# A change to a kernel

A Trainium2 kernel in Tile. Each change is traced through the code before it is run; then its result is given, and at the end why.

## The inputs

From the reference program:

~~~python
D_MODEL = 1024
BATCH = 1
SEQ = 128
DEPTH = 2
DEC_BATCH = 1
DEC_SEQ = 1024
PAST_LEN = 256
GRID_W = 64
ROPE_THETA = 10000.0
NORM_EPS = 1e-6
Q_BLOCK = 128
D_MIX = D_MODEL
BRANCH = D_MIX // 4
HEAD_DIM = 64
GQA_HEADS = BRANCH // HEAD_DIM
GQA_KV_HEADS = GQA_HEADS // 2
GLA_HEADS = 4
GLA_DV = BRANCH // GLA_HEADS
GLA_DK = GLA_DV // 2
GLA_LR = 16
GLA_TAU = 16.0
GLA_CHUNK = 64
MLA_HEADS = 4
MLA_V = BRANCH // MLA_HEADS
MLA_NOPE = 64
MLA_ROPE = 32
MLA_Q_RANK = 3 * D_MODEL // 16
MLA_KV_RANK = D_MODEL // 8
SSD_HEADS = 4
SSD_HEAD_DIM = BRANCH // SSD_HEADS
SSD_GROUPS = 2
SSD_STATE = 64
SSD_CONV = 5
SSD_CHUNK = 64
SSD_CONV_CH = BRANCH + 2 * SSD_GROUPS * SSD_STATE
PROJ_SIZES = (
    GQA_HEADS * HEAD_DIM, GQA_KV_HEADS * HEAD_DIM, GQA_KV_HEADS * HEAD_DIM, BRANCH,
    GLA_HEADS * GLA_DK, GLA_HEADS * GLA_DK, GLA_HEADS * GLA_DV, 2 * GLA_LR, BRANCH,
    MLA_Q_RANK, MLA_KV_RANK, MLA_ROPE, BRANCH,
    BRANCH, SSD_CONV_CH, 2 * SSD_HEADS,
)
~~~

The reference program's inputs, by name, type and shape:

~~~text
x_prompt: float32 [1, 128, 1024]
x_sample: float32 [1, 1024, 1024]
c: float32 [1, 1024]
cache_gqa_k: float32 [1, 2, 256, 2, 64]
cache_gqa_v: float32 [1, 2, 256, 2, 64]
cache_mla_ckv: float32 [1, 2, 256, 128]
cache_mla_krope: float32 [1, 2, 256, 32]
state_gla: float32 [1, 2, 2, 4, 32, 64]
state_ssd: float32 [1, 2, 2, 4, 64, 64]
c_ctx: float32 [1024]
w_ada: float32 [2, 1024, 3072]
b_ada: float32 [2, 3072]
norm_pre: float32 [2, 1024]
norm_post: float32 [2, 1024]
w_in: float32 [2, 1024, 2952]
w_out: float32 [2, 1024, 1024]
gqa_q_norm: float32 [2, 64]
gqa_k_norm: float32 [2, 64]
gla_w_gate: float32 [2, 2, 16, 128]
gla_b_gate: float32 [2, 2, 128]
gla_norm: float32 [2, 64]
mla_q_norm: float32 [2, 192]
mla_kv_norm: float32 [2, 128]
mla_w_uq: float32 [2, 192, 384]
mla_w_ukv: float32 [2, 128, 512]
ssd_conv_w: float32 [2, 5, 512]
ssd_conv_b: float32 [2, 512]
ssd_dt_bias: float32 [2, 2, 4]
ssd_a_log: float32 [2, 2, 4]
ssd_d: float32 [2, 4]
ssd_norm: float32 [2, 256]
~~~

## The kernel

This version passes the check below. Parts that the changes do not touch are left out, as marked.

~~~python
from contextlib import ExitStack
from itertools import chain, zip_longest
import concourse.bass as bass
import concourse.tile as tile
from concourse import mybir
from concourse._compat import with_exitstack
F32 = mybir.dt.float32
F32R = mybir.dt.float32r
I32 = mybir.dt.int32
AF = mybir.ActivationFunctionType
ALU = mybir.AluOpType
AX = mybir.AxisListType
PSUM = bass.MemoryType.PSUM
DRAM = bass.MemoryType.DRAM
L = 2
D = 1024
KD = 8
T = 9
TOK = T * 128
KT = 11
KEYS = KT * 128
WO_AT, WO_N = 5, 5
STEPS = (13, 19, 13, 25, 22, 20, 19, 0)
EPS = 1e-6
G_XBC, G_SM, G_LV, G_QK, G_GQA, G_MLA, G_MG = 0, 512, 808, 1320, 1832, 2344, 2696
PROJ = 2952
@with_exitstack
def hybrid_trunk_kernel(ctx: ExitStack, tc: tile.TileContext, a):
    nc = tc.nc
    pe, dve, act, pool, sp = nc.tensor, nc.vector, nc.scalar, nc.gpsimd, nc.sync
    const = ctx.enter_context(tc.tile_pool(name="const", bufs=1))
    vec = ctx.enter_context(tc.tile_pool(name="vec", bufs=1))
    dram = ctx.enter_context(tc.tile_pool(name="dram", bufs=1, space=DRAM))
    ps = ctx.enter_context(tc.tile_pool(name="ps", bufs=1, space=PSUM))
    def psA(name="psA"):
        return ps.tile([128, 512], F32, name=name, tag="A", bufs=2)
    def psB(name="psB"):
        return ps.tile([128, 512], F32, name=name, tag="B", bufs=2)
    def psC(name="psC"):
        return ps.tile([128, 512], F32, name=name, tag="C", bufs=1)
    def psD(name="psD"):
        return ps.tile([128, 512], F32, name=name, tag="D", bufs=3)
    flip = [0]
    def psAB(name="psP"):
        flip[0] ^= 1
        return psA(name) if flip[0] else psB(name)
    cc = const.tile([128, KD, 2], F32, name="cc")
    sp.dma_start(out=cc, in_=a["cc"])
    th0 = const.tile([128, KD, 2], F32, name="th0")
# ... lines 50 to 52 left out
    cch = const.tile([128, KD, 4], F32R, name="cch")
    dve.tensor_copy(cch[:, :, 0:2], cc)
    dve.tensor_tensor(out=cch[:, :, 2:4], in0=cc, in1=cch[:, :, 0:2], op=ALU.subtract)
    sel = const.tile([4, 2], F32, name="sel")
    sp.dma_start(out=sel, in_=a["sel"])
    mhalf = const.tile([128, 8], F32, name="mhalf")
    pool.memset(mhalf, -0.5)
    zero = const.tile([128, 1], F32, name="zero")
    pool.memset(zero, 0.0)
    pick = const.tile([128, 2, 2], F32, name="pick")
# ... lines 63 to 65 left out
    ident = const.tile([128, 128], F32, name="ident")
    identr = const.tile([128, 128], F32R, name="identr")
    tri = const.tile([128, 3, 128], F32, name="tri")
    TRI_F, TRI_B, ONES = (tri[:, i, :] for i in range(3))
    mask = tri.bitcast(I32)
    gcum = const.tile([128, 2, 131], F32, name="gcum")
    strict = const.tile([128, 2, 128], F32R, name="strict")
    bm = const.tile([128, 256], F32, name="bm")
    hm = const.tile([128, 4], F32, name="hm")
    def load_constants(pl):
        dve.tensor_copy(identr, ident)
        for x, name in ((tri, "tri"), (gcum, "gcum"), (bm, "bm"), (hm, "hm")):
            sp.dma_start(out=x, in_=a[name])
        st = pl.tile([128, 2, 128], F32, name="st")
        sp.dma_start(out=st, in_=a["strict"])
        dve.tensor_copy(strict, st)
    def scratch(name, shape):
        return dram.tile(shape, F32, name=name)
    def rstd(rs, ss, n, c):
        pool.tensor_scalar(out=rs, in0=ss, scalar1=1.0 / n, scalar2=EPS, op0=ALU.mult, op1=ALU.add)
        pool.tensor_tensor(out=rs, in0=rs, in1=mhalf[:, 0:c], op=ALU.pow)
    def bcast_row(dst, src):
        sp.dma_start(out=dst, in_=src.partition_broadcast(128))
    def ada_cols(p, k0, n, part, ac, sc, l):
        x = (ac if part == 1 else sc)[:, k0:k0 + n, :]
        bc = vec.tile([128, 2, KD], F32, name="bc", tag="bc", bufs=2)
        sp.dma_start(out=bc, in_=a["b_col"][l])
        dve.tensor_tensor(out=x, in0=p[:, 0:2 * n].rearrange("p (k r) -> p k r", r=2),
                          in1=bc[:, part, k0:k0 + n].unsqueeze(2).to_broadcast([128, n, 2]), op=ALU.add)
        if part == 1:
            np_c = vec.tile([128, KD], F32, name="np_c", tag="np_c", bufs=2)
            sp.dma_start(out=np_c, in_=a["norm_pre"][l])
            dve.scalar_tensor_tensor(out=x, in0=x, scalar=1.0, in1=np_c[:, k0:k0 + n].unsqueeze(2).to_broadcast([128, n, 2]),
                                     op0=ALU.add, op1=ALU.mult)
    def ada0(wpool, ac, sc, between):
        for n, (part, half) in enumerate(((1, 0), (0, 0), (1, 1), (0, 1))):
            o = part * D + half * 512
            p = psAB("ada")
            for k in range(KD):
                st = wpool.tile([128, 512], F32, name="ast", tag="ast", bufs=11)
                load = sp.dma_start(out=st, in_=a["w_ada"][0, k * 128:(k + 1) * 128, o:o + 512])
                hi = wpool.tile([128, 512], F32R, name="ahi", tag="ahi", bufs=4)
                act.copy(hi, st)
                lo = wpool.tile([128, 512], F32R, name="alo", tag="alo", bufs=4)
                (pool if k % 4 == 3 else dve).tensor_tensor(out=lo, in0=st, in1=hi, op=ALU.subtract)
                ada_rows(p, k, hi, lo)
            mod = wpool.tile([4, 512], F32, name="mod", tag="mod", bufs=2)
# ... lines 113 to 117 left out
    def ada_rows(p, k, hi, lo):
        pe.matmul(p[0:4, :], lhsT=cch[:, k, :], rhs=hi, start=(k == 0), stop=False, skip_group_check=True)
        pe.matmul(p[0:2, :], lhsT=cch[:, k, 0:2], rhs=lo, start=False, stop=(k == KD - 1), skip_group_check=True)
    def ada_put(mod, half, part, ac, sc, l):
        p = psD("adaT")
        for k in range(4):
            pe.matmul(p[:, 2 * k:2 * k + 2], lhsT=mod[:, k * 128:(k + 1) * 128], rhs=sel, start=(k == 0), stop=(k == 3),
                      skip_group_check=True)
        ada_cols(p, half * 4, 4, part, ac, sc, l)
    def ada_steps(l, parts, wpool, ac, sc, d_gate):
        for part, half in parts:
            o = part * D + half * 512
            acc = wpool.tile([128, 2, 512], F32, name="acc", tag="acc", bufs=1)
            for k in range(KD):
                st = wpool.tile([128, 512], F32, name="ast", tag="ast", bufs=2)
                sp.dma_start(out=st, in_=a["w_ada"][l, k * 128:(k + 1) * 128, o:o + 512])
                for r in range(2):
# ... lines 135 to 137 left out
                    elif r and part == 2:
                        pr = wpool.tile([128, 512], F32, name="pr", tag="pr", bufs=1)
# ... lines 140 to 145 left out
            if part == 2:
                gr = wpool.tile([2, 512], F32, name="gr", tag="gr", bufs=1)
# ... lines 148 to 159 left out
    PARTS = [(p, h) for p in (1, 0, 2) for h in range(2)]
    def mod_tiles(l):
        return (vec.tile([128, KD, 2], F32, name="ac", bufs=2), vec.tile([128, KD, 2], F32, name="sc", bufs=2),
                scratch(f"d_gate{l}", [2, D]))
    def make_xh(xt, xh, wk):
        ss = wk.tile([128, 1], F32, name="ss", tag="ss", bufs=2)
        rs = wk.tile([128, 1], F32, name="rs", tag="rs", bufs=2)
        act.activation(out=xh, in_=xt, func=AF.Square, accum_out=ss)
        rstd(rs, ss, D, 1)
        dve.tensor_scalar(out=xh, in0=xt, scalar1=rs, scalar2=None, op0=ALU.mult)
        return xh
    def make_h(l, xh, t, ac, sc, hh, hl, wk, hb):
        r = 0 if t == 0 else 1
        h32 = wk.tile([128, KD, 128], F32, name="h32", tag="h32", bufs=hb)
# ... lines 174 to 190 left out
    def load_w(src, n, wpool, tag="w", bufs=None):
        bufs = bufs or WB[0]
        st = wpool.tile([128, 512], F32, name=f"{tag}st", tag=f"{tag}st", bufs=WB[1] if tag == "w" else 2)
        loads.append(sp.dma_start(out=st[:, 0:n], in_=src).ins)
        hi = wpool.tile([128, 512], F32R, name=f"{tag}hi", tag=f"{tag}hi", bufs=bufs)
        dve.tensor_copy(hi[:, 0:n], st[:, 0:n])
        lo = wpool.tile([128, 512], F32R, name=f"{tag}lo", tag=f"{tag}lo", bufs=bufs)
        eng = pool if tag == "w" and WB[2] else dve
        WB[2] = WB[2] if WB[2] > 1 else 1 - WB[2]
        eng.tensor_tensor(out=lo[:, 0:n], in0=st[:, 0:n], in1=hi[:, 0:n], op=ALU.subtract)
        return hi, lo
    def mm3(p, pairs, first=True, last=True):
        n = len(pairs)
        for i, (lt, rh) in enumerate(pairs):
            pe.matmul(p, lhsT=lt, rhs=rh, start=(first and i == 0), stop=(last and i == n - 1))
    def proj_tok(l, hh, hl, wpool, off, n, consume, rows=iter(())):
        ws = [load_w(a["w_in"][l, k * 128:(k + 1) * 128, off:off + n], n, wpool) for k in range(KD)]
        next(rows, None)
        next(rows, None)
        for t in range(T):
            next(rows, None)
            p = psAB()
            s = slice(t * 128, (t + 1) * 128)
            pairs = [(k, x, i) for k in range(KD) for x, i in ((hh, 0), (hh, 1), (hl, 0))]
            if t < 2:
                pairs.sort(key=lambda z: z[1] is hl)
            pairs = [(x[:, k, s], ws[k][i][:, 0:n]) for k, x, i in pairs]
            mm3(p[:, 0:n], pairs)
            consume(t, p)
            for _ in range(2 - t % 2):
                next(steps_[0], None)
    def proj_T(l, hh, hl, wpool, off, nct, consume, after=None):
# ... lines 223 to 240 left out
    WB = [10, 3, 2]
    def x_rows(l, t):
        if l:
            return d_x[t * 128:(t + 1) * 128, :]
        return a["x_prompt"] if t == 0 else a["x_sample"][(t - 1) * 128:t * 128, :]
    SIDES = ("right", "left")
    hTp = ctx.enter_context(ExitStack())
    def open_h(l):
        p = hTp.enter_context(tc.tile_pool(name="hT", bufs=1, side=SIDES[0], reuse_waits="tile"))
        return (p.tile([128, KD, TOK], F32R, name="hh"), p.tile([128, KD, TOK], F32R, name="hl"))
# ... lines 251 to 254 left out
    wk0 = st0.enter_context(tc.tile_pool(name="wk0", bufs=1, side=SIDES[1], reuse_waits="tile"))
    def x_hat(t):
        xt = wk0.tile([128, D], F32, name="xt", tag="xt", bufs=2)
        sp.dma_start(out=xt, in_=x_rows(0, t))
        return make_xh(xt, wk0.tile([128, D], F32, name="xh", tag="xh", bufs=4), wk0)
    def open_first(l, st):
        return st.enter_context(tc.tile_pool(name=f"f{l}", bufs=1, side=SIDES[1], reuse_waits="tile"))
    xhs = {}
    fp = open_first(0, st0)
    with tc.tile_pool(name="wa", bufs=1, side=SIDES[1], reuse_waits="tile") as wa0:
        def between():
            sp.dma_start(out=ident, in_=a["ident"])
            xhs[0] = x_hat(0)
        ada_load = ada0(wa0, *mods[0][0:2], between)
    def first_rows():
        for t in range(T):
            for i in range(t, min(t + 3, T)):
                if i not in xhs:
                    xhs[i] = x_hat(i)
            make_h(0, xhs.pop(t), t, mods[0][0], mods[0][1], hh, hl, wk0, 2)
            yield
    below = ()
    for l in range(L):
# ... lines 278 to 284 left out
        d_gt = scratch(f"d_gt{l}", [4, 128, TOK])
# ... lines 286 to 289 left out
        hgn = vec.tile([128, 256], F32, name="hgn")
# ... lines 291 to 295 left out
        else:
            WB[:] = (8, 4, 1)
            wp = st1.enter_context(tc.tile_pool(name=f"w{l}", bufs=1, side=sd, reuse_waits="tile"))
        def cons_lv(t, p):
            vt = qk.tile([128, 768], F32, name="vv", tag=("QA0", "QB0")[t % 2]) if l else fp.tile([128, 768], F32, name="vv", tag="vv", bufs=2)
            vv, th = vt[:, 0:512], vt[:, 512:768]
            act.copy(vv[:, 0:256], p[:, 0:256])
            act.activation(out=th, in_=p[:, 256:512], func=AF.Tanh, scale=0.5)
            dve.scalar_tensor_tensor(out=th, in0=th, scalar=1.0, in1=p[:, 256:512], op0=ALU.add, op1=ALU.mult)
            pool.tensor_tensor(out=vv[:, 256:512], in0=th, in1=hgn, op=ALU.mult)
            sp.dma_start(out=d_tok[t, :, 0:512], in_=vv)
        with tc.issue_after(ada_load) if l == 0 else ExitStack():
            proj_tok(l, hh, hl, wp if l else fp, G_LV, 512, cons_lv, first_rows() if l == 0 else iter(()))
        with tc.issue_after(loads[-1]):
            if l == 0:
                load_constants(fp)
            g6 = vec.tile([128, 384], F32, name="g6")
            bcast_row(g6, a["g6"][l])
            gq = vec.tile([128, 192], F32, name="gq")
            bcast_row(gq, a["mla_q_norm"][l])
            gkv = vec.tile([128, 128], F32, name="gkv")
            bcast_row(gkv, a["mla_kv_norm"][l])
            dvec = vec.tile([128, 256], F32, name="dvec")
            bcast_row(dvec, a["ssd_d"][l])
            sng = vec.tile([128, 256], F32, name="sng")
            bcast_row(sng, a["ssd_norm"][l])
            dtb = vec.tile([128, 8], F32, name="dtb")
            bcast_row(dtb, a["dt_bias"][l])
            nea = vec.tile([128, 8], F32, name="nea")
# ... lines 325 to 327 left out
            cw = vec.tile([128, 4, 6], F32, name="cw")
            sp.dma_start(out=cw, in_=a["conv"][l])
            dve.tensor_scalar(out=cw, in0=cw, scalar1=0.5, scalar2=None, op0=ALU.mult)
            wg = vec.tile([33, 256], F32, name="wg")
# ... lines 332 to 335 left out
        lp = lps.enter_context(tc.tile_pool(name=f"lp{l}", bufs=1, side=op, reuse_waits="tile"))
        qT = lp.tile([128, 2, TOK], F32, name="qT")
        kT = lp.tile([128, KEYS], F32, name="kT")
        vg = lp.tile([128, KT, 128], F32, name="vg")
        qn = lp.tile([128, 2, TOK], F32, name="qn")
        qr = lp.tile([128, TOK], F32, name="qr")
        ckh = lp.tile([128, KEYS], F32R, name="ckh")
        ckl = lp.tile([128, KEYS], F32R, name="ckl")
        krt = lp.tile([128, KT, 32], F32, name="krt")
        dtv = lp.tile([128, T, 8], F32, name="dtv")
        av = lp.tile([128, T, 8], F32, name="av")
        avh = lp.tile([128, T, 8], F32R, name="avh")
        avl = lp.tile([128, T, 8], F32R, name="avl")
        ec = lp.tile([128, 216], F32, name="ec")
        wdt = lp.tile([128, 2, T, 4], F32, name="wdt")
        WB[:] = (8, 2, 2) if l + 1 < L else (8, 4, 2)
        with st1:
            if l + 1 < L:
                wp = st1.enter_context(tc.tile_pool(name=f"w{l}", bufs=1, side=sd, reuse_waits="tile"))
                mods[l + 1] = mod_tiles(l + 1)
                wa = st1.enter_context(tc.tile_pool(name=f"was{l}", bufs=1, side=sd, reuse_waits="tile"))
                steps_[0] = chain(ada_steps(l, PARTS[4:6] if l == 0 else (), wa, *mods[l]), ada_steps(l + 1, PARTS, wa, *mods[l + 1]))
            wks = ExitStack()
            wk = wks.enter_context(tc.tile_pool(name=f"wka{l}", bufs=1, side=sd, reuse_waits="tile"))
            lgl = wk.tile([128, T, 32], F32, name="lgl")
            def cons_sm(t, p):
                th = wk.tile([128, 256], F32, name="th", tag="th", bufs=2)
                act.activation(out=th, in_=p[:, 0:256], func=AF.Tanh, scale=0.5)
                dve.scalar_tensor_tensor(out=th, in0=th, scalar=1.0, in1=p[:, 0:256], op0=ALU.add, op1=ALU.mult)
                sp.dma_start(out=d_sz[t], in_=th)
                act.copy(lgl[:, t, :], p[:, 256:288])
                dve.tensor_tensor(out=dtv[:, t, :], in0=p[:, 288:296], in1=dtb, op=ALU.add)
            proj_tok(l, hh, hl, wp, G_SM, 296, cons_sm)
            def sm(name):
                return wk.tile([128, T, 8], F32, name=name)
# ... lines 371 to 398 left out
            glT = wk.tile([33, TOK], F32, name="glT")
# ... lines 400 to 405 left out
            for t0, n in ((0, 2), (2, 2), (4, 2), (6, 2), (8, 1)):
# ... lines 407 to 412 left out
                lx = wk.tile([128, 512], F32, name="lx", tag="lx", bufs=1)
                le = wk.tile([128, 512], F32, name="le", tag="le", bufs=1)
# ... lines 415 to 421 left out
            def gate_out(dst, ch, p):
                g = wk.tile([128, 384], F32, name="gg", tag="gg", bufs=2)
                act.activation(out=g, in_=p[:, 0:384], func=AF.Tanh, scale=0.5)
                dve.scalar_tensor_tensor(out=g, in0=g, scalar=1.0, in1=p[:, 0:384], op0=ALU.add, op1=ALU.mult)
                sp.dma_start(out=dst[:, ch * 384:(ch + 1) * 384], in_=g)
            proj_T(l, hh, hl, wp, G_MG, 2, lambda ct, ch, p: gate_out(d_gt[2 + ct], ch, p))
            wks.close()
            with tc.tile_pool(name=f"cv{l}", bufs=1, side=sd, reuse_waits="tile") as cv:
                xp = {}
                def cons_xbc(ct, ch, p):
                    if ch == 0:
                        x = xp[ct] = cv.tile([128, 1160], F32, name="xpad", tag="xpad", bufs=2)
                        pool.memset(x[:, 0:2], 0.0)
                        pool.memset(x[:, 130:134], 0.0)
                        pool.memset(x[:, 1158:1160], 0.0)
                        act.copy(x[:, 2:130], p[:, 0:128])
                        act.copy(x[:, 134:390], p[:, 128:384])
                    else:
                        act.copy(xp[ct][:, 6 + ch * 384:6 + (ch + 1) * 384], p[:, 0:384])
                def after_xbc(ct):
                    x = xp.pop(ct)
                    y = cv.tile([128, 1156], F32, name="yc", tag="yc", bufs=2)
# ... lines 444 to 453 left out
                    if ct < 3:
                        for t0, n in ((0, 3), (3, 3), (6, 3)):
# ... lines 456 to 460 left out
                            xs = cv.tile([128, 3, 128], F32, name="xs", tag="xs", bufs=2)
# ... lines 462 to 464 left out
            wk = wks.enter_context(tc.tile_pool(name=f"wkb{l}", bufs=1, side=sd, reuse_waits="tile"))
            def cons_gqa(t, p):
                kt = 0 if t == 0 else t + 2
                ropes = wk.tile([128, 192], F32, name="ropes", tag="ropes", bufs=2)
                sp.dma_start(out=ropes, in_=a["rope"][t * 128:(t + 1) * 128, :])
                act.copy(vg[:, kt, :], p[:, 384:512])
                sq = wk.tile([128, 384], F32, name="sq", tag="sq", bufs=2)
                act.activation(out=sq, in_=p[:, 0:384], func=AF.Square)
                ss = wk.tile([128, 6], F32, name="ss6", tag="ss6", bufs=2)
                dve.tensor_reduce(out=ss, in_=sq.rearrange("p (h d) -> p h d", d=64), axis=AX.X, op=ALU.add)
                rstd(ss, ss, 64, 6)
                z = wk.tile([128, 384], F32, name="z", tag="z", bufs=2)
                dve.tensor_tensor(out=z.rearrange("p (h d) -> p h d", d=64), in0=p[:, 0:384].rearrange("p (h d) -> p h d", d=64),
                                  in1=ss.unsqueeze(2).to_broadcast([128, 6, 64]), op=ALU.mult)
                pool.tensor_tensor(out=z, in0=z, in1=g6, op=ALU.mult)
                if t == 0:
                    act.dma_start(out=a["o_gqa_k"][l], in_=z[:, 256:384])
                    act.dma_start(out=a["o_gqa_v"][l], in_=vg[:, 0, :])
                r = wk.tile([128, 384], F32, name="r", tag="r", bufs=2)
# ... lines 484 to 497 left out
                act.copy(qT[:, :, t * 128:(t + 1) * 128], tp[:, 0:256].rearrange("p (a b) -> p a b", b=128))
                act.copy(kT[:, kt * 128:(kt + 1) * 128], tp[:, 256:384])
            proj_tok(l, hh, hl, wp, G_GQA, 512, cons_gqa)
            ck = wk.tile([128, 2, 128], F32, name="ck", tag="z", bufs=2)
            sp.dma_start(out=ck, in_=a["cache_k"][l].rearrange("(t p) c -> p t c", p=128))
            sp.dma_start(out=vg[:, 1:3, :], in_=a["cache_v"][l].rearrange("(t p) c -> p t c", p=128))
# ... lines 504 to 507 left out
            c1h = wk.tile([128, TOK], F32R, name="c1h")
            c1l = wk.tile([128, TOK], F32R, name="c1l")
            c2s = wk.tile([128, TOK], F32R, name="c2s")
            def cons_mla(t, p):
                kt = 0 if t == 0 else t + 2
                ropes = wk.tile([128, 192], F32, name="ropes", tag="ropes", bufs=2)
                sp.dma_start(out=ropes, in_=a["rope"][t * 128:(t + 1) * 128, :])
                z = wk.tile([128, 384], F32, name="z", tag="z", bufs=2)
                ss = wk.tile([128, 6], F32, name="ss6", tag="ss6", bufs=2)
# ... lines 517 to 527 left out
                r = wk.tile([128, 384], F32, name="r", tag="r", bufs=2)
# ... lines 529 to 548 left out
            cc2 = wk.tile([128, 2, 128], F32, name="ck", tag="z", bufs=2)
# ... lines 550 to 557 left out
            u2h = wp.tile([128, 512], F32R, name="whi", tag="whi", bufs=WB[0])
            u2 = wp.tile([128, 512], F32, name="wst", tag="wst", bufs=WB[1])
# ... lines 560 to 562 left out
            u2l = wp.tile([128, 512], F32R, name="wlo", tag="wlo", bufs=WB[0])
            pool.tensor_tensor(out=u2l[0:64, :], in0=u2[0:64, :], in1=u2h[0:64, :], op=ALU.subtract)
            for ch in range(3):
                s = slice(ch * 384, (ch + 1) * 384)
                rc = wk.tile([128, 384], F32, name="rc", tag="sq", bufs=2)
                sp.dma_start(out=rc, in_=a["ropeT"][0, :, s])
                rn = wk.tile([128, 384], F32, name="rn", tag="r", bufs=2)
                sp.dma_start(out=rn, in_=a["ropeT"][1, :, s])
                for ct in range(4):
# ... lines 572 to 579 left out
                    else:
                        z = wk.tile([128, 384], F32, name="z", tag="z", bufs=2)
# ... lines 582 to 585 left out
            KA, KB, QA, QB = [], [], [], []
            def qk_tiles(pl, i):
                KA.append(pl.tile([128, KEYS], F32R, name=f"KA{i}"))
                KB.append(pl.tile([98, KEYS], F32R, name=f"KB{i}"))
                QA.append(pl.tile([128, TOK], F32R, name=f"QA{i}"))
                QB.append(pl.tile([98, TOK], F32R, name=f"QB{i}"))
            qk = st2.enter_context(tc.tile_pool(name=f"qk{l}", bufs=1, side=op, reuse_waits="tile"))
            qk_tiles(qk, 0)
            mxp = st2.enter_context(tc.tile_pool(name=f"mxp{l}", bufs=1, side=op, reuse_waits="tile"))
            state = {}
            def maxima(sets, mpass, mr, psX=psA):
                qb = sets[3]
                mx = mxp.tile([128, T, 3], F32, name="mx", tag="mx", bufs=2)
                lt_m, rh_m = mpass
                for t in range(T):
# ... lines 601 to 611 left out
                    nm = mxp.tile([128, 4], F32, name="nm", tag="nm", bufs=2)
# ... lines 613 to 616 left out
                    m = mxp.tile([128, 4, 2], F32R, name="m", tag="m", bufs=2)
# ... lines 618 to 625 left out
            KC = [slice(o, o + 352) for o in range(0, KEYS, 352)]
            QC = [slice(o, o + 384) for o in range(0, TOK, 384)]
            def both(xs, ys):
                for _ in zip_longest(xs, ys):
                    yield
            def prep_gqa(h):
                kv = h // 2
                ka, kb, qa, qb = sets = KA[kv], KB[kv], QA[h % 2], QB[h % 2]
                r = slice(kv * 64, kv * 64 + 64)
                r2 = slice(64 - kv * 64, 128 - kv * 64)
                rq = slice((h % 2) * 64, (h % 2) * 64 + 64)
                rq2 = slice(64 - (h % 2) * 64, 128 - (h % 2) * 64)
                q = qT[:, h // 2, :]
                eng = pool if h else dve
                def rest():
                    for x in QC:
                        act.copy(qb[0:64, x], q[rq, x])
                        yield
                    if h % 2 == 0:
                        act.copy(kb[64:66, :], ONES[64:66, 0:1].to_broadcast([2, KEYS]))
                        for x in KC:
                            eng.tensor_tensor(out=kb[0:64, x], in0=kT[r, x], in1=ka[r, x], op=ALU.subtract)
                            yield
                if h % 2 == 0:
                    for x in KC:
                        act.copy(ka[r, x], kT[r, x])
                        act.copy(ka[r2, x], kT[r, x])
                        yield
                for x in QC:
                    act.copy(qa[rq, x], q[rq, x])
                    eng.tensor_tensor(out=qa[rq2, x], in0=q[rq, x], in1=qa[rq, x], op=ALU.subtract)
                    yield
                yield from both(maxima(sets, (qa, ka), 64, psA if h else psD), rest())
            def run_gqa(h):
                kv = h // 2
                if h % 2 == 0:
                    state["v"] = yield from v_tiles(vg, kv)
                    state["st"] = {}
                yield attend(h, [(KA[kv], QA[h % 2]), (KB[kv][0:66], QB[h % 2][0:66])], 64.0 ** -0.5, *state["v"], d_gt[kv], kv, state["st"])
            wk = wks.enter_context(tc.tile_pool(name=f"wkg{l}", bufs=1, side=sd, reuse_waits="tile"))
            mxs = prep_gqa(0)
            def cons_qk(ct, ch, p):
                if ct < 2:
                    g = wk.tile([128, 384], F32, name="gg", tag="gg", bufs=2)
                    act.copy(g, p[:, 0:384])
                    sp.dma_start(out=d_qk[ct, :, ch * 384:(ch + 1) * 384], in_=g)
                else:
                    gate_out(d_gt[ct - 2], ch, p)
                for _ in range(2):
                    next(mxs, None)
# ... lines 676 to 680 left out
        with ExitStack() as sta:
            sks = ExitStack()
            sk = sks.enter_context(tc.tile_pool(name=f"sk{l}", bufs=1, side=op, reuse_waits="tile"))
            nrm = sta.enter_context(tc.tile_pool(name=f"nrm{l}", bufs=1, side=sd, reuse_waits="tile"))
            at = sta.enter_context(tc.tile_pool(name=f"at{l}", bufs=1, side=sd, reuse_waits="tile"))
            qk_tiles(at, 1)
            def W(shape, name, bufs=1, dt=F32, tag=None):
                return sk.tile(shape, dt, name=name, tag=tag or name, bufs=bufs)
            def put_oT(kd, t, o):
                tp = psD("oT")
                for i in range(2):
                    pe.transpose(tp[:, i * 128:(i + 1) * 128], o[:, i * 128:(i + 1) * 128], ident)
                os_ = W([128, 2, 128], "s_oT", 2)
                act.copy(os_, tp[:, 0:256].rearrange("p (a b) -> p a b", b=128))
                sp.dma_start(out=d_oT[kd:kd + 2, :, t * 128:(t + 1) * 128].rearrange("a p c -> p a c"), in_=os_)
            def heads(x):
                return x.rearrange("p (h d) -> p h d", d=64)
# ... lines 698 to 700 left out
            def gla(d):
                S = W([128, 256], f"g_S{d}", 2)
                sp.dma_start(out=S, in_=a["st_gla"][l, d])
                for n, t in enumerate([*(range(T - 1, 0, -1) if d else range(1, T)), 0]):
                    last = n == T - 2
                    if t == 0:
                        S = None
# ... lines 708 to 715 left out
                    E = W([128, 131], f"g_E{d}")
# ... lines 717 to 738 left out
                    A = Az[d]
# ... lines 740 to 744 left out
                    if not last:
                        U = psD("U")
# ... lines 747 to 760 left out
                    S = Sn
# ... lines 762 to 782 left out
            def h_rows(t, d):
                return a["st_ssd"][l, d] if t == (T - 1 if d else 1) else d_hs[d, t]
            def ssd_states(d):
                Hs = [W([128, 256], f"d_H{d}{i}") for i in range(2)]
                H = Hs[0]
                sp.dma_start(out=H, in_=a["st_ssd"][l, d])
                pool.memset(Hs[1], 0.0)
                for t in [*(range(T - 1, 1, -1) if d else range(1, T - 1)), 0]:
# ... lines 791 to 795 left out
                    U = psD("dU")
# ... lines 797 to 809 left out
                    H = Hn
                    sp.dma_start(out=d_hs[d, t - 1 if d else t + 1], in_=H)
                    yield
            def ssd_out():
                for t in (0, 4, 5, 3, 6, 2, 7, 1, 8):
# ... lines 815 to 827 left out
                    for d, tr in enumerate((TRI_F, TRI_B)):
                        R = []
# ... lines 830 to 839 left out
                    DT = W([128, 4, 128], "d_DT")
# ... lines 841 to 886 left out
            wko = stk.enter_context(tc.tile_pool(name=f"wko{l}", bufs=1, side=op, reuse_waits="tile"))
            wo = st3.enter_context(tc.tile_pool(name=f"wo{l}", bufs=1, side=op, reuse_waits="tile"))
            wh, wl = [], []
            def load_wo(k):
                w = wo.tile([128, D], F32, name="wost", tag="wost", bufs=2)
                sp.dma_start(out=w, in_=a["w_out"][l, k * 128:(k + 1) * 128, :])
                if k < WO_N:
                    h, lo = (wo.tile([128, D], F32R, name=f"wo{x}{k}") for x in "hl")
                elif k == WO_N:
                    hl = lp.tile([128, 2, D], F32R, name="wohl", tag="qT")
                    h, lo = hl[:, 0, :], hl[:, 1, :]
                else:
                    h, lo = (lp.tile([128, D], F32R, name=f"wo{k}", tag=x) for x in (("ckh", "ckl"), ("qr", "kT"))[k - WO_N - 1])
                act.copy(h, w)
                (pool if k % 2 else dve).tensor_tensor(out=lo, in0=w, in1=h, op=ALU.subtract)
                wh.append(h)
                wl.append(lo)
            QBLK = ((0, 128, (0,)), (128, 512, tuple(range(1, KT))), (640, 512, tuple(range(1, KT))))
            def attend(h, spasses, scale, vh, vl, gate_rows, kd, st):
                for b, (q0, nq, kts) in enumerate(QBLK):
                    qs = slice(q0, q0 + nq)
                    po = psC("po")
                    for j, kt in enumerate(kts):
                        ks = slice(kt * 128, (kt + 1) * 128)
                        sp_ = psB("st")
                        for i, (kx, qx) in enumerate(spasses):
                            anchors["pe"] = pe.matmul(sp_[:, 0:nq], lhsT=kx[:, ks], rhs=qx[:, qs], start=(i == 0), stop=(i == len(spasses) - 1))
                        Ph = at.tile([128, 512], F32R, name="Ph", tag="Ph", bufs=5)
                        act.activation(out=Ph[:, 0:nq], in_=sp_[:, 0:nq], func=AF.Exp, scale=scale)
                        P = at.tile([128, 512], F32, name="P", tag="P", bufs=5)
                        anchors["act"] = act.activation(out=P[:, 0:nq], in_=sp_[:, 0:nq], func=AF.Exp, scale=scale)
                        Pl = at.tile([128, 512], F32R, name="Pl", tag="Pl", bufs=2)
                        anchors["pool" if j % 2 else "dve"] = (pool if j % 2 else dve).tensor_tensor(out=Pl[:, 0:nq], in0=P[:, 0:nq],
                                                                                                     in1=Ph[:, 0:nq], op=ALU.subtract)
                        last = j == len(kts) - 1
                        pe.matmul(po[0:65, 0:nq], lhsT=vh[:, kt, :], rhs=Ph[:, 0:nq], start=(j == 0), stop=False, skip_group_check=True)
                        pe.matmul(po[0:65, 0:nq], lhsT=vh[:, kt, :], rhs=Pl[:, 0:nq], start=False, stop=False, skip_group_check=True)
                        pe.matmul(po[0:64, 0:nq], lhsT=vl[:, kt, :], rhs=Ph[:, 0:nq], start=False, stop=last, skip_group_check=True)
                        if not last:
                            yield
                    if h % 2 == 0:
                        st[b] = nrm.tile([128, 512 if b else 128], F32, name=f"Ou{b}", tag=f"Ou{b}")
                    O = st[b]
                    i = h % 2
                    den = nrm.tile([1, 512], F32, name="den", tag="den", bufs=1)
                    act.copy(den[:, 0:nq], po[64:65, 0:nq])
                    sp.dma_start(out=d_den[kd, i, qs], in_=den[:, 0:nq])
                    act.copy(O[64 * i:64 * i + 64, 0:nq], po[0:64, 0:nq])
                    if i:
                        c = nq // 64
                        rc = nrm.tile([128, 8], F32, name="rc", tag="rc", bufs=2)
                        for j in range(2):
                            sp.dma_start(out=rc[64 * j:64 * j + 64, 0:c], in_=d_den[kd, j, qs].rearrange("(p c) -> p c", c=c))
                        dve.reciprocal(out=rc[:, 0:c], in_=rc[:, 0:c])
                        R = nrm.tile([128, 512], F32, name="R", tag="R", bufs=2)
                        for j in range(2):
                            sp.dma_start(out=d_rec[kd, j, qs].rearrange("(p c) -> p c", c=c), in_=rc[64 * j:64 * j + 64, 0:c])
                            sp.dma_start(out=R[64 * j:64 * j + 64, 0:nq], in_=d_rec[kd, j, qs].partition_broadcast(64))
                        g = nrm.tile([128, 512], F32, name="gt", tag="gt", bufs=2)
                        sp.dma_start(out=g[:, 0:nq], in_=gate_rows[:, qs])
                        dve.scalar_tensor_tensor(out=g[:, 0:nq], in0=O, scalar=0.5, in1=g[:, 0:nq], op0=ALU.mult, op1=ALU.mult)
                        pool.tensor_tensor(out=g[:, 0:nq], in0=g[:, 0:nq], in1=R[:, 0:nq], op=ALU.mult)
                        sp.dma_start(out=d_oT[kd, :, qs], in_=g[:, 0:nq])
                    yield
            def v_tiles(v, i):
                vh = at.tile([128, KT, 65], F32R, name="vh", tag="vh", bufs=2)
                vl = at.tile([128, KT, 64], F32R, name="vl", tag="vl", bufs=2)
                x = v[:, :, i * 64:(i + 1) * 64]
                dve.tensor_copy(vh[:, :, 64:65], ONES[:, 0:KT].unsqueeze(2))
                for k in (slice(0, 6), slice(6, KT)):
                    dve.tensor_copy(vh[:, k, 0:64], x[:, k])
                    dve.tensor_tensor(out=vl[:, k], in0=x[:, k], in1=vh[:, k, 0:64], op=ALU.subtract)
                    yield
                return vh, vl
            def prep_mla(h):
                pr, i = h // 2, h % 2
                ka, kb, qa, qb = KA[i], KB[i], QA[i], QB[i]
                if h == 0:
                    wu = at.tile([128, 512], F32, name="wu", tag="P", bufs=5)
                    wuhl = lp.tile([128, 2, TOK], F32R, name="wuhl", tag="qT")
                    wuh, wul = wuhl[:, 0, 0:512], wuhl[:, 1, 0:512]
                    sp.dma_start(out=wu, in_=a["w_ukv"][l])
                    dve.tensor_copy(wuh, wu)
                    pool.tensor_tensor(out=wul, in0=wu, in1=wuh, op=ALU.subtract)
                    state["w"] = wuh, wul
                    yield
                wuh, wul = state["w"]
                if pr == 0:
                    for t0, n in ((0, 4), (4, 4), (8, 3)):
# ... lines 976 to 979 left out
                        act.copy(ka[64:96, s], tp[0:32, 0:n * 128])
                        dve.tensor_tensor(out=ka[96:128, s], in0=tp[0:32, 0:n * 128], in1=ka[64:96, s], op=ALU.subtract)
                        yield
                if i == 0:
                    kn = state["kn"] = lp.tile([128, KEYS], F32, name="kn", tag="kT")
                    vm = state["vm"] = lp.tile([128, KT, 128], F32, name="vm", tag="vg")
                kn, vm = state["kn"], state["vm"]
                r = slice(i * 64, i * 64 + 64)
                rr = slice(h * 32, h * 32 + 32)
# ... lines 989 to 1000 left out
                def rest():
                    c = slice(256 + pr * 128, 384 + pr * 128)
                    for t0, n in ((0, 4), (4, 4), (8, 3)) if i == 0 else ():
                        p = psB("vm")
                        for j in range(n):
                            s = slice((t0 + j) * 128, (t0 + j + 1) * 128)
                            for m, (x, y) in enumerate(((ckh, wuh), (ckl, wuh), (ckh, wul))):
                                pe.matmul(p[:, j * 128:(j + 1) * 128], lhsT=x[:, s], rhs=y[:, c], start=(j + m == 0),
                                          stop=(j == n - 1 and m == 2), skip_group_check=True)
                        act.copy(vm[:, t0:t0 + n, :], p[:, 0:n * 128].rearrange("p (t c) -> p t c", c=128))
                        yield
                    for x in QC:
                        dve.tensor_tensor(out=qa[0:64, x], in0=qn[r, pr, x], in1=qb[0:64, x], op=ALU.subtract)
                        act.copy(qa[96:128, x], qr[rr, x])
                        dve.tensor_tensor(out=qa[64:96, x], in0=qr[rr, x], in1=qb[64:96, x], op=ALU.subtract)
# ... lines 1016 to 1024 left out
            def run_mla(h):
                pr, i = h // 2, h % 2
                if i == 0:
                    state["st"] = {}
                vh, vl = yield from v_tiles(state["vm"], i)
                yield attend(h, [(KA[i][0:96], QB[i][0:96]), (KA[i], QA[i]), (KB[i], QB[i])], 96.0 ** -0.5, vh, vl, d_gt[2 + pr], 6 + pr,
                             state["st"])
            anchors = {}
            def paced(steps):
                with ExitStack() as st:
                    for x in anchors.values():
                        st.enter_context(tc.issue_after(x.ins))
                    return next(steps, None)
            def weights():
                for k in range(KD):
                    load_wo(k)
                    yield
# ... lines 1042 to 1045 left out
                def nxt():
                    if n < 7:
                        f, g, h = heads_[n + 1]
                        yield from f(h)
                        for x in g(h):
                            box.append(x)
                            yield
# ... lines 1053 to 1081 left out
            def op_start(t):
                ot = wo.tile([128, KD, 128], F32, name="ot", tag="wost", bufs=2)
                if t % 2:
                    oo = (ot, *(qk.tile([128, KD, 128], F32R, name=f"o{x}", tag=f"{x}0") for x in ("QA", "QB")))
                else:
                    o = lp.tile([128, 2, KD, 128], F32R, name="ohl", tag="qn")
                    oo = (ot, o[:, 0], o[:, 1])
                px = (psA, psD)[t] if t < 2 else (psA if t % 2 else psB)
                pp = (px("op"), px("op"))
                op_part(t, slice(0, WO_N), pp, oo)
                return pp, oo
# ... lines 1093 to 1095 left out
        if True:
            wk = wko
            gn = [qk.tile([128, D], F32, name="gn0", tag="KB0"), lp.tile([128, D], F32, name="gn1", tag="vg")]
            npst = wk.tile([128, D], F32, name="npst", tag="h32")
# ... lines 1100 to 1103 left out
            for t in range(T):
# ... lines 1105 to 1110 left out
                y = qk.tile([128, D], F32, name="y", tag="KA0")
                ss = wk.tile([128, 2], F32, name="ss2", tag="ss2", bufs=2)
                for hf in range(2):
                    sq = wk.tile([128, 512], mybir.dt.bfloat16, name="sq", tag="sq")
                    act.activation(out=sq, in_=pp[hf], func=AF.Square, accum_out=ss[:, hf:hf + 1])
                rs = wk.tile([128, 1], F32, name="rs2", tag="rs2", bufs=2)
# ... lines 1117 to 1121 left out
                xt = qk.tile([128, D], F32, name="xt", tag="KB0")
                act.dma_start(out=xt, in_=x_rows(l, t))
                dve.tensor_tensor(out=y, in0=y, in1=xt, op=ALU.add)
                if l + 1 < L:
                    sp.dma_start(out=d_x[s, :], in_=y)
                    make_h(l + 1, make_xh(y, qk.tile([128, D], F32, name="xh", tag="KB0"), wk), t, mods[l + 1][0], mods[l + 1][1], hh, hl, wk, 1)
# ... lines 1128 to 1133 left out
def _constants(np):
# ... lines 1135 to 1137 left out
    gt = 1.0 - le
# ... lines 1139 to 1149 left out
    def rope(rot):
        nf = rot // 4
        inv = (np.float32(10000.0) ** (-np.arange(nf, dtype=np.float32) / np.float32(nf))).astype(np.float32)
        ang = np.stack([row[:, None] * inv, col[:, None] * inv], axis=1).astype(np.float64)
        c, s = np.cos(ang), np.sin(ang)
        c = np.stack([c, c], axis=2).reshape(1024, rot)
        s = np.stack([-s, s], axis=2).reshape(1024, rot)
        c = np.concatenate([np.ones((128, rot)), c]).astype(np.float32)
        s = np.concatenate([np.zeros((128, rot)), s]).astype(np.float32)
        return c, s
    c64, s64 = rope(64)
    c32, s32 = rope(32)
    return {
# ... lines 1163 to 1167 left out
        "sel": np.tile(np.eye(2, dtype=np.float32), (2, 1)),
# ... lines 1169 to 1171 left out
        "ropeT": np.stack([np.tile(c32.T, (4, 1)), np.tile(s32.T, (4, 1))]),
    }
def _layout(np, x):
# ... lines 1175 to 1186 left out
    at, off = {}, 0
    for n, s in zip(names, sizes):
        at[n] = np.arange(off, off + s)
# ... lines 1190 to 1192 left out
    o["g6"] = np.concatenate([np.tile(f["gqa_q_norm"], (1, 4)), np.tile(f["gqa_k_norm"], (1, 2))], axis=1)
    o["gla_norm"] = np.tile(f["gla_norm"], (1, 4))
# ... lines 1195 to 1224 left out
_OUTS = {
# ... lines 1226 to 1228 left out
def kernel(**inputs):
# ... lines 1230 to 1236 left out
    for name, v in _layout(_np, inputs).items():
        v = _np.ascontiguousarray(v)
        arrays[f"in_{name}_dram"] = v
        aps[name] = nc.dram_tensor(f"in_{name}_dram", v.shape, _mybir.dt.from_np(v.dtype), kind="ExternalInput").ap()
    for name, shape in _OUTS.items():
        aps[name] = nc.dram_tensor(f"{name}_dram", shape, F32, kind="ExternalOutput").ap()
# ... lines 1243 to 1253 left out
~~~

## The check

Each version is built for the chip and then run in the instruction-level simulator with its race detector on. The run must end, and the outputs must be finite and agree with the reference within bounds. A version can fail by a data race, a semaphore race, a deadlock, NaN or inf, wrong values, a read of memory that it has not written, or a refusal by the build. The simulator fills memory that was never written with NaN and refuses most reads of bytes that still belong to an earlier tile. Tile gives a tile its slot at its first write; tiles of one tag take their slots in the order in which the code first writes them, while other ready work may be reordered; a deadlock over slots is found when the kernel is built.

## Change 1, to the kernel above

~~~diff
--- before.py
+++ after.py
@@ -336,7 +336,7 @@
         lp = lps.enter_context(tc.tile_pool(name=f"lp{l}", bufs=1, side=op, reuse_waits="tile"))
         qT = lp.tile([128, 2, TOK], F32, name="qT")
         kT = lp.tile([128, KEYS], F32, name="kT")
-        vg = lp.tile([128, KT, 128], F32, name="vg")
+        vg = lp.tile([128, KT, 2, 65], F32, name="vg")
         qn = lp.tile([128, 2, TOK], F32, name="qn")
         qr = lp.tile([128, TOK], F32, name="qr")
         ckh = lp.tile([128, KEYS], F32R, name="ckh")
@@ -467,7 +467,7 @@
                 kt = 0 if t == 0 else t + 2
                 ropes = wk.tile([128, 192], F32, name="ropes", tag="ropes", bufs=2)
                 sp.dma_start(out=ropes, in_=a["rope"][t * 128:(t + 1) * 128, :])
-                act.copy(vg[:, kt, :], p[:, 384:512])
+                act.copy(vg[:, kt, :, 0:64], p[:, 384:512].rearrange("p (h d) -> p h d", d=64))
                 sq = wk.tile([128, 384], F32, name="sq", tag="sq", bufs=2)
                 act.activation(out=sq, in_=p[:, 0:384], func=AF.Square)
                 ss = wk.tile([128, 6], F32, name="ss6", tag="ss6", bufs=2)
@@ -479,7 +479,7 @@
                 pool.tensor_tensor(out=z, in0=z, in1=g6, op=ALU.mult)
                 if t == 0:
                     act.dma_start(out=a["o_gqa_k"][l], in_=z[:, 256:384])
-                    act.dma_start(out=a["o_gqa_v"][l], in_=vg[:, 0, :])
+                    act.dma_start(out=a["o_gqa_v"][l].rearrange("t (h d) -> t h d", d=64), in_=vg[:, 0, :, 0:64])
                 r = wk.tile([128, 384], F32, name="r", tag="r", bufs=2)
                 zs = z.rearrange("p (h x f) -> p h x f", x=2, f=16)
                 ws_ = sq.rearrange("p (h x f) -> p h x f", x=2, f=16)
@@ -500,7 +500,10 @@
             proj_tok(l, hh, hl, wp, G_GQA, 512, cons_gqa)
             ck = wk.tile([128, 2, 128], F32, name="ck", tag="z", bufs=2)
             sp.dma_start(out=ck, in_=a["cache_k"][l].rearrange("(t p) c -> p t c", p=128))
-            sp.dma_start(out=vg[:, 1:3, :], in_=a["cache_v"][l].rearrange("(t p) c -> p t c", p=128))
+            pool.memset(vg[:, :, :, 64:65], 1.0)
+            for t in range(2):
+                sp.dma_start(out=vg[:, 1 + t, :, 0:64],
+                             in_=a["cache_v"][l][t * 128:(t + 1) * 128, :].rearrange("p (h d) -> p h d", d=64))
             tp = psD("ckT")
             for i in range(2):
                 pe.transpose(tp[:, i * 128:(i + 1) * 128], ck[:, i, :], ident)
@@ -659,9 +662,8 @@
             def run_gqa(h):
                 kv = h // 2
                 if h % 2 == 0:
-                    state["v"] = yield from v_tiles(vg, kv)
                     state["st"] = {}
-                yield attend(h, [(KA[kv], QA[h % 2]), (KB[kv][0:66], QB[h % 2][0:66])], 64.0 ** -0.5, *state["v"], d_gt[kv], kv, state["st"])
+                yield attend(h, [(KA[kv], QA[h % 2]), (KB[kv][0:66], QB[h % 2][0:66])], 64.0 ** -0.5, vg, kv, d_gt[kv], kv, state["st"])
             wk = wks.enter_context(tc.tile_pool(name=f"wkg{l}", bufs=1, side=sd, reuse_waits="tile"))
             mxs = prep_gqa(0)
             def cons_qk(ct, ch, p):
@@ -902,7 +904,7 @@
                 wh.append(h)
                 wl.append(lo)
             QBLK = ((0, 128, (0,)), (128, 512, tuple(range(1, KT))), (640, 512, tuple(range(1, KT))))
-            def attend(h, spasses, scale, vh, vl, gate_rows, kd, st):
+            def attend(h, spasses, scale, v, vi, gate_rows, kd, st):
                 for b, (q0, nq, kts) in enumerate(QBLK):
                     qs = slice(q0, q0 + nq)
                     po = psC("po")
@@ -911,17 +913,10 @@
                         sp_ = psB("st")
                         for i, (kx, qx) in enumerate(spasses):
                             anchors["pe"] = pe.matmul(sp_[:, 0:nq], lhsT=kx[:, ks], rhs=qx[:, qs], start=(i == 0), stop=(i == len(spasses) - 1))
-                        Ph = at.tile([128, 512], F32R, name="Ph", tag="Ph", bufs=5)
-                        act.activation(out=Ph[:, 0:nq], in_=sp_[:, 0:nq], func=AF.Exp, scale=scale)
-                        P = at.tile([128, 512], F32, name="P", tag="P", bufs=5)
+                        P = at.tile([128, 512], F32, name="P", tag="P", bufs=6)
                         anchors["act"] = act.activation(out=P[:, 0:nq], in_=sp_[:, 0:nq], func=AF.Exp, scale=scale)
-                        Pl = at.tile([128, 512], F32R, name="Pl", tag="Pl", bufs=2)
-                        anchors["pool" if j % 2 else "dve"] = (pool if j % 2 else dve).tensor_tensor(out=Pl[:, 0:nq], in0=P[:, 0:nq],
-                                                                                                     in1=Ph[:, 0:nq], op=ALU.subtract)
                         last = j == len(kts) - 1
-                        pe.matmul(po[0:65, 0:nq], lhsT=vh[:, kt, :], rhs=Ph[:, 0:nq], start=(j == 0), stop=False, skip_group_check=True)
-                        pe.matmul(po[0:65, 0:nq], lhsT=vh[:, kt, :], rhs=Pl[:, 0:nq], start=False, stop=False, skip_group_check=True)
-                        pe.matmul(po[0:64, 0:nq], lhsT=vl[:, kt, :], rhs=Ph[:, 0:nq], start=False, stop=last, skip_group_check=True)
+                        pe.matmul(po[0:65, 0:nq], lhsT=v[:, kt, vi, :], rhs=P[:, 0:nq], start=(j == 0), stop=last)
                         if not last:
                             yield
                     if h % 2 == 0:
@@ -948,21 +943,11 @@
                         pool.tensor_tensor(out=g[:, 0:nq], in0=g[:, 0:nq], in1=R[:, 0:nq], op=ALU.mult)
                         sp.dma_start(out=d_oT[kd, :, qs], in_=g[:, 0:nq])
                     yield
-            def v_tiles(v, i):
-                vh = at.tile([128, KT, 65], F32R, name="vh", tag="vh", bufs=2)
-                vl = at.tile([128, KT, 64], F32R, name="vl", tag="vl", bufs=2)
-                x = v[:, :, i * 64:(i + 1) * 64]
-                dve.tensor_copy(vh[:, :, 64:65], ONES[:, 0:KT].unsqueeze(2))
-                for k in (slice(0, 6), slice(6, KT)):
-                    dve.tensor_copy(vh[:, k, 0:64], x[:, k])
-                    dve.tensor_tensor(out=vl[:, k], in0=x[:, k], in1=vh[:, k, 0:64], op=ALU.subtract)
-                    yield
-                return vh, vl
             def prep_mla(h):
                 pr, i = h // 2, h % 2
                 ka, kb, qa, qb = KA[i], KB[i], QA[i], QB[i]
                 if h == 0:
-                    wu = at.tile([128, 512], F32, name="wu", tag="P", bufs=5)
+                    wu = at.tile([128, 512], F32, name="wu", tag="P", bufs=6)
                     wuhl = lp.tile([128, 2, TOK], F32R, name="wuhl", tag="qT")
                     wuh, wul = wuhl[:, 0, 0:512], wuhl[:, 1, 0:512]
                     sp.dma_start(out=wu, in_=a["w_ukv"][l])
@@ -982,7 +967,8 @@
                         yield
                 if i == 0:
                     kn = state["kn"] = lp.tile([128, KEYS], F32, name="kn", tag="kT")
-                    vm = state["vm"] = lp.tile([128, KT, 128], F32, name="vm", tag="vg")
+                    vm = state["vm"] = lp.tile([128, KT, 2, 65], F32, name="vm", tag="vg")
+                    pool.memset(vm[:, :, :, 64:65], 1.0)
                 kn, vm = state["kn"], state["vm"]
                 r = slice(i * 64, i * 64 + 64)
                 rr = slice(h * 32, h * 32 + 32)
@@ -1007,7 +993,7 @@
                             for m, (x, y) in enumerate(((ckh, wuh), (ckl, wuh), (ckh, wul))):
                                 pe.matmul(p[:, j * 128:(j + 1) * 128], lhsT=x[:, s], rhs=y[:, c], start=(j + m == 0),
                                           stop=(j == n - 1 and m == 2), skip_group_check=True)
-                        act.copy(vm[:, t0:t0 + n, :], p[:, 0:n * 128].rearrange("p (t c) -> p t c", c=128))
+                        act.copy(vm[:, t0:t0 + n, :, 0:64], p[:, 0:n * 128].rearrange("p (t h d) -> p t h d", h=2, d=64))
                         yield
                     for x in QC:
                         dve.tensor_tensor(out=qa[0:64, x], in0=qn[r, pr, x], in1=qb[0:64, x], op=ALU.subtract)
@@ -1026,8 +1012,7 @@
                 pr, i = h // 2, h % 2
                 if i == 0:
                     state["st"] = {}
-                vh, vl = yield from v_tiles(state["vm"], i)
-                yield attend(h, [(KA[i][0:96], QB[i][0:96]), (KA[i], QA[i]), (KB[i], QB[i])], 96.0 ** -0.5, vh, vl, d_gt[2 + pr], 6 + pr,
+                yield attend(h, [(KA[i][0:96], QB[i][0:96]), (KA[i], QA[i]), (KB[i], QB[i])], 96.0 ** -0.5, state["vm"], i, d_gt[2 + pr], 6 + pr,
                              state["st"])
             anchors = {}
             def paced(steps):
~~~

### Trace

1. The diff, hunk by hunk.
 - `vg` in pool `lp` goes from [128, KT, 128] to [128, KT, 2, 65] F32: 5632 to 5720 bytes per partition.
 - `cons_gqa` writes `vg[:, kt, :, 0:64]` from PSUM columns 384:512.
 - The `o_gqa_v` store reads `vg[:, 0, :, 0:64]`.
 - The cache load becomes two DMAs into kt 1 and 2, and a Pool memset puts 1.0 in column 64.
 - `run_gqa` drops `v_tiles` and passes `vg, kv`.
 - `attend` takes `v, vi`. Tiles `Ph` and `Pl` go, `P` gets 6 buffers, and three matmuls into `po` become one F32 matmul.
 - `v_tiles` is deleted, and `wu` follows tag `P` with bufs=6.
 - `prep_mla` makes `vm` [128, KT, 2, 65] on tag `vg`, with a Pool memset of its ones column.
 - `rest` copies PSUM into `vm[:, t0:t0+n, :, 0:64]`.
 - `run_mla` passes `state["vm"], i`.

2. Are all bytes of `vg` written before `attend` reads them? `kt = 0 if t == 0 else t + 2` gives 0, 3, 4, ..., 10 for t = 0..8. The two DMAs give kt 1 and 2. The memset gives column 64 for all 11 kt and both heads. Source `p[:, 384:512]` split as h=2, d=64 matches [128, 2, 64]. Each `cache_v` half is [128, 128], split the same way. The coverage is complete, and `memset` is on Pool to SBUF, which is legal.

3. The store for t = 0: `a["o_gqa_v"][l]` as [128, 2, 64] against `vg[:, 0, :, 0:64]`, also [128, 2, 64]. Partitions come from dim 0 and the last dim is contiguous in 256-byte runs. The later memset touches only column 64, disjoint from this read.

4. The new matmul: `lhsT=v[:, kt, vi, :]` is [128, 65] F32, `rhs=P[:, 0:nq]` is [128, up to 512] F32, and the output is `po[0:65, 0:nq]`, 2048 bytes, one bank. Both operands are F32, as with `mod` and `sel` in `ada_put`. Start is set at j = 0 and stop at the last j. For b = 0, `kts` is (0,), so both flags fall on one matmul. For b = 1 the first is kt 1, a middle one kt 5 and the last kt 10. One group is open in tag C at a time. Row 64 gets the sum of P through the ones column, which `den` reads. The full-precision product replaces the three-term split, so the values hold up.

5. Space: pool `at` loses `Ph` (5 × 2048), `Pl` (2 × 2048), `vh` (2 × 2860) and `vl` (2 × 2816), and gains one `P` (2048). The `vg` tile in pool `lp` gains 88 bytes. `gn1`, 4096 bytes on tag `vg`, still fits its slot. The net is a reduction.

6. `anchors` now holds only "pe" and "act". `paced` iterates whatever keys exist, so the missing pool and dve entries raise nothing. Prep work on Pool and DVE merely loses an ordering hint.

7. Lifetime of `vg`. Before, `v_tiles(vg, kv)` copied into `vh` and `vl` during the preparation of heads 0 and 2, so the last read of `vg` came before head 3's attention began. Now each `attend` for heads 0 to 3 reads `vg` up to its last kt. What takes the `vg` slot next? `vm = ... lp.tile(..., name="vm", tag="vg")` in `prep_mla` when `i == 0`. Tag `vg` in `lp` has bufs=1, so the two tiles share a single slot.

8. When is `prep_mla(0)` issued? `nxt()` takes `heads_[n + 1]`, runs `f(h)` and then `g(h)`, while head n attends; the list itself and the driving loop are left out. The order can be bounded from printed lines: `kn` takes tag `kT`, and `prep_gqa(2)` reads `kT`, so the GQA heads must precede the MLA heads. Head 3's attention is therefore the one beside `prep_mla(0)`. `STEPS` has 25 at index 3. The old preparation of head n+1 has about that many yields: for n = 0, 3 (QC) plus about 9 (maxima) plus the final item is 13, equal to `STEPS[0]`. So preparation is spread over `attend`, which yields 1 + 10 + 10 = 21 times.

9. Trip through the overlap. In `prep_mla(0)`, one step handles `wu` and three handle the `ka[64:96]` rows; then, at the following step, `pool.memset(vm[:, :, :, 64:65], 1.0)` is traced. That is `vm`'s first write, so it needs the slot of `vg`. Head 3 still has many kt to do, each with `pe.matmul(... lhsT=v[:, kt, vi, :] ...)` reading `vg`. The slot is freed only when all accessors of `vg` are done, so the memset must wait for head 3's last P·V matmul. Can the scheduler simply delay the memset and finish head 3 first?

10. That depends on what head 3 shares with work stuck behind `vm`. In `rest`, three trips for (0,4), (4,4), (8,3) each do `p = psB("vm")`, matmuls, then `act.copy(vm[:, t0:t0 + n, :, 0:64], ...)`. The matmuls read `ckh`, `ckl`, `wuh` and `wul`, none of which wait for `vm`. The copy does. Tag B has bufs=2, and `sp_ = psB("st")` in `attend` uses it too. First writes on a tag follow code order:
 - vm p0 takes one B slot, to be freed only by a copy into `vm`;
 - the next `st` of head 3 uses the other slot and frees it;
 - vm p1 takes that second slot, also held for a copy into `vm`;
 - the next `st` of head 3 finds no free B slot.
 
 Head 3 then cannot compute scores, so its P·V matmuls never finish, `vg` is not released, `vm` gets no slot, and p0 and p1 are not evacuated. The cycle is closed. Extra `P` buffers do not help, since B comes first.

11. Could the steps of `rest` all fall after head 3's last `psB("st")`? The `vm` copies are the first items of `rest`, running beside `maxima`, around the middle of 25 steps, while v preparation and the next attend generator used to come after. With 21 attention yields, several `st` tiles of block 2 follow. The exact pacing lines are left out, but `nxt` must deliver head 4's generator by the end of head 3.

12. The second MLA pair repeats the pattern: `prep_mla(2)` takes tag `vg` again while `run_mla(1)` attends with `state["vm"]`, the old tile. Its own `rest` again fills tag B. It is met later than step 10.

13. Weighing. Layout, coverage, operand legality and space in steps 2 to 5 hold. The fault is that `vg` and `vm` are now live throughout attention but share one slot with the tile prepared meanwhile, and evacuation of tag B waits on that slot. The forecast is a deadlock over slots, found at build; the remaining doubt is the unseen pacing.

Verdict before the run: it deadlocks (chance of passing: 5 in 100).

### Result

The version deadlocked.

~~~text
DeadlockException: Deadlock detected!
Tile vm_6888 (needed by I-6889, InstMemset from kernel.py::971) is waiting for a slot of tag 'vg' of pool 'lp0' (bufs=1); all of that tag's slots are held by vg_1065.
Tile gn0_8557 (needed by I-8561, InstDMACopy from kernel.py::1087) is waiting for a slot of tag 'KB0' of pool 'qk0' (bufs=1); all of that tag's slots are held by KB0_3696.
Tile vm_7038 (needed by I-7039, InstMatmult from kernel.py::994) is waiting for a slot of tag 'B' of pool 'ps' (bufs=2); all of that tag's slots are held by vm_6968, vm_7015.
Tile gt_7777 (needed by I-7778, InstDMACopy from kernel.py::941) is waiting for a slot of tag 'gt' (without tag= or offset=, a tile's tag is its name) of pool 'nrm0' (bufs=2); all of that tag's slots are held by gt_7214, gt_7586.
Tile wost_8265 (needed by I-8266, InstDMACopy from kernel.py::894) is waiting for a slot of tag 'wost' (without tag= or offset=, a tile's tag is its name) of pool 'wo0' (bufs=2); all of that tag's slots are held by wost_8254, wost_8259.
Tile wohl_8256 (needed by I-8257, InstTensorCopy from kernel.py::902) is waiting for a slot of tag 'qT' of pool 'lp0' (bufs=1); all of that tag's slots are held by wuhl_6844.
Tile wo6_8261 (needed by I-8263, InstTensorCopy from kernel.py::902) is waiting for a slot of tag 'ckh' of pool 'lp0' (bufs=1); all of that tag's slots are held by ckh_1068.
If the tiles on a line above must be live at the same time, raise bufs= for their tag or give some of them another tag.
  line 1228, in kernel: with _tile.TileContext(nc, schedule_with_timeline_sim=True) as tc:
~~~

## Trying a fix

Steps 9 and 10 found this: `vm_6888`, first written by the memset at 971, waits on tag `vg`, held by `vg_1065`, while `vm_6968` and `vm_7015` hold both slots of tag `B`. The first tile refused there is the third copy group, `vm_7038`, rather than an `st` tile.

~~~diff
--- before.py
+++ after.py
@@ -968,5 +968,5 @@
                 if i == 0:
                     kn = state["kn"] = lp.tile([128, KEYS], F32, name="kn", tag="kT")
-                    vm = state["vm"] = lp.tile([128, KT, 2, 65], F32, name="vm", tag="vg")
+                    vm = state["vm"] = at.tile([128, KT, 2, 65], F32, name="vm", tag="vm", bufs=2)
                     pool.memset(vm[:, :, :, 64:65], 1.0)
                 kn, vm = state["kn"], state["vm"]
~~~

Each `vm` gets a slot of its own, so neither pair waits for the value tile still being read, and tag `B` can be emptied. Two slots cost about 11440 bytes in `at`, against about 25688 given up by `Ph`, `Pl`, `vh` and `vl` less 2048 for the sixth `P`. `gn1` still follows `vg` after head 3. Remaining risks are the left-out pacing lines, with fewer preparation yields, and 88 more bytes of `vg` in `lp`. Chance of passing: 86 in 100.

The patched version passed the check.

The run confirms that giving `vm` its own tag with two slots in `at` ends the deadlock in both layers, that the space suffices, and that no second fault was hidden; the patched version was not run on a chip. It cures the fault for the check and adds no order. It gives up about 11440 bytes in `at` and keeps the whole change. A separate two-slot tag in `lp` would also break the wait, its space untested.

## Why change 1 failed

A slot with bufs=1 passes to the next tile of its tag once all accessors of the tile in it are done. The passing kernel reused tag `vg` in the same way; the early copy by `v_tiles` protected it, since attention then read `vh` and `vl` and left `vg` free for the next `vm`.

On a chip. The build stops while the instructions are being ordered, so no program exists and nothing reaches a chip.

The trace in hindsight. Steps 7, 9 and 10 decided it: one `vg` slot, the memset waiting on it, and tag `B` filled by tiles whose copies need `vm`.

Step 10 leaves out one tile of its order: the message shows the third `rest` tile as the first waiter for tag `B`. Slots of one tag go in code order, so any later `st` tile of head 3 queues behind it, and the cycle closes all the same.

Recounted and right: 5632 and 5720 bytes, the 88-byte growth, kt 0 and 3 to 10 plus 1 and 2, and 21 attention yields.

Steps 8 and 11 rested on left-out pacing lines; the result settles that doubt. Step 12's second cycle was not seen by itself in any run. The patched version rules it out, since the second pair's `vm` takes the second slot while the first is still read.

To carry over. When a change removes an early copy and lets a long loop read the original tile, check which tile takes that tag next, whether the tag has a free slot for it, and whether work prepared beside the loop holds slots of any tag that the loop needs while waiting for that one.
